# A change to a kernel

A Trainium2 kernel in raw Bass. Each change is traced through the code before it is run; then its result is given, and at the end why.

## The inputs

From the reference program:

~~~python
D_MODEL = 1024
BATCH = 1
SEQ = 1024
DEPTH = 2
N_MIXERS = 2
N_LAYERS_A = (DEPTH + 1) // 2
N_LAYERS_B = DEPTH // 2
CHUNK = 64
EPS = 1e-6
GDN_HEADS = 8
GDN_DK = 128
GDN_DV = 128
GDN_CONV = 4
GDN_QK = GDN_HEADS * GDN_DK
GDN_V = GDN_HEADS * GDN_DV
GDN_QKV = 2 * GDN_QK + GDN_V
GDN_IN = 2 * GDN_QK + 2 * GDN_V + 2 * GDN_HEADS
GLA_HEADS = 4
GLA_DK = D_MODEL // 2 // GLA_HEADS
GLA_DV = D_MODEL // GLA_HEADS
GLA_GATE_RANK = 16
GLA_TAU = 16.0
GLA_K = GLA_HEADS * GLA_DK
GLA_V = GLA_HEADS * GLA_DV
GLA_IN = 2 * GLA_K + 2 * GLA_V + GLA_GATE_RANK
D_FF = 2816
FFN_CONV = 3
kernel_name = "hybrid_gdn_gla_convglu_sandwich"
_drawn_inputs = setup_inputs
def setup_inputs(seed: int = 0) -> dict:
    key = jax.random.key(seed)
    ks = jax.random.split(key, 20)
    f32 = jnp.float32
    nrm = lambda k, shape, scale: jax.random.normal(k, shape, f32) * scale
    gain = lambda k, shape: 1.0 + 0.05 * jax.random.normal(k, shape, f32)
    dt = jnp.exp(jax.random.uniform(ks[4], (N_LAYERS_A, GDN_HEADS), f32,
                                    np.log(1e-3), np.log(1e-1)))
    return {
        "x": jax.random.normal(ks[0], (BATCH, SEQ, D_MODEL), f32),
        "gdn_w_in": nrm(ks[1], (N_LAYERS_A, D_MODEL, GDN_IN), D_MODEL ** -0.5),
        "gdn_conv_w": nrm(ks[2], (N_LAYERS_A, GDN_CONV, GDN_QKV), GDN_CONV ** -0.5),
        "gdn_a_log": jnp.log(jax.random.uniform(ks[3], (N_LAYERS_A, GDN_HEADS), f32, 1.0, 16.0)),
        "gdn_dt_bias": dt + jnp.log(-jnp.expm1(-dt)),
        "gdn_o_norm": gain(ks[5], (N_LAYERS_A, GDN_DV)),
        "gdn_w_out": nrm(ks[6], (N_LAYERS_A, GDN_V, D_MODEL), GDN_V ** -0.5),
        "gla_w_in": nrm(ks[7], (N_LAYERS_B, D_MODEL, GLA_IN), D_MODEL ** -0.5),
        "gla_w_gate_up": nrm(ks[8], (N_LAYERS_B, GLA_GATE_RANK, GLA_K), GLA_GATE_RANK ** -0.5),
        "gla_gate_bias": nrm(ks[9], (N_LAYERS_B, GLA_K), 0.1),
        "gla_o_norm": gain(ks[10], (N_LAYERS_B, GLA_DV)),
        "gla_w_out": nrm(ks[11], (N_LAYERS_B, GLA_V, D_MODEL), GLA_V ** -0.5),
        "mix_pre_norm": gain(ks[12], (DEPTH, D_MODEL)),
        "mix_post_norm": gain(ks[13], (DEPTH, D_MODEL)),
        "ffn_pre_norm": gain(ks[14], (DEPTH, D_MODEL)),
        "ffn_post_norm": gain(ks[15], (DEPTH, D_MODEL)),
        "ffn_w_up": nrm(ks[16], (DEPTH, D_MODEL, 2 * D_FF), D_MODEL ** -0.5),
        "ffn_conv_w": nrm(ks[17], (DEPTH, FFN_CONV, 2 * D_FF), FFN_CONV ** -0.5),
        "ffn_w_down": nrm(ks[18], (DEPTH, D_FF, D_MODEL), D_FF ** -0.5),
    }
def setup_inputs(seed=0):
    import zlib
    import numpy as np
    out = dict(_drawn_inputs(seed))
    spreads = {}
    factors = {}
    for name, (base, spread) in spreads.items():
        noise = np.random.default_rng([zlib.crc32(name.encode()), seed]).standard_normal(out[name].shape)
        drawn = base * np.exp(spread * noise) if base else spread * noise
        out[name] = __import__('jax').numpy.asarray(drawn.astype(out[name].dtype))
    for name, factor in factors.items():
        out[name] = (out[name] * factor).astype(out[name].dtype)
    return out
~~~

## The kernel

This version passes the check below. Parts that the changes do not touch are left out, as marked.

~~~python
import math
from contextlib import ExitStack
import concourse.bass as bass
from concourse import mybir
P = 128
T = 1024
D = 1024
KT = D // P
NT = T // P
HALF = 512
EPS = 1e-6
F32 = mybir.dt.float32
# ... lines 13 to 50 left out
class FirstWeight:
# ... lines 52 to 61 left out
    def high(self, act):
        act.wait_ge(self.s_raw, 16)
        act.activation(self.w_hi[:, :], self.raw[:, :], ACT.Copy).then_inc(self.s_hi, 1)
# ... lines 65 to 74 left out
def ffn(nc, ctx, layer, w_up, conv_w, w_down, x_hi, x_lo, acc, ahead):
# ... lines 76 to 93 left out
    s_silu = sem("gate_activated")
# ... lines 95 to 132 left out
    def gpsimd(pool):
        def split(g, c):
            pool.wait_ge(s_hi, 6 * g + c + 1)
            k = slot(c)
            pool.tensor_tensor(w_lo[k][:, :], raw[k][:, :], w_hi[k][:, :].bitcast(F32), ALU.subtract) \
                .then_inc(s_lo, 1)
# ... lines 139 to 142 left out
    def scalar(act):
        def high(g, c):
            act.wait_ge(s_raw[slot(c)], 16 * turn(g, c) + 16)
            if isinstance(g, int):
                if c >= RING:
                    act.wait_ge(s_up, c - RING + 1)
            elif c in (3, 4):
                act.wait_ge(s_bank, 2 * NT * g)
            else:
                act.wait_ge(s_up, 4 * g + (0, 1, 2, None, None, 3)[c])
            act.activation(w_hi[slot(c)][:, :], raw[slot(c)][:, :], ACT.Copy).then_inc(s_hi, 1)
        def silu(g, j):
            act.wait_ge(s_conv, 4 * g + 2 * j + 1)
            act.activation(gate[:, :], gate[:, :], ACT.Silu).then_inc(s_silu, 1)
# ... lines 157 to 181 left out
    def add_down(dve, g, start, stop):
        for b in range(start, stop):
            dve.wait_ge(s_bank, 2 * NT * g + b + 1)
            part = acc[:, b // 2, (b % 2) * HALF:(b % 2 + 1) * HALF]
            dve.tensor_tensor(part, down_ps[b % 4][:, :], part, ALU.add).then_inc(s_free, 1)
    def add_tile(dve, c, s):
        for half in range(2):
            dve.wait_ge(s_bank, 2 * NT * (GROUPS - 1) + 2 * c + half + 1)
            part = acc[:, bass.ds(c, 1), half * HALF:(half + 1) * HALF].rearrange("p a d -> p (a d)")
            dve.tensor_tensor(part, down_ps[2 * s + half][:, :], part, ALU.add).then_inc(s_free, 1)
    def vector(dve):
        def conv(g, k, out, down=None):
# ... lines 194 to 205 left out
            dve.scalar_tensor_tensor(out=out[:, 2:T], in0=src[:, 0:T - 2], scalar=w[:, 0, 0:1],
                                     in1=out[:, 2:T], op0=ALU.mult, op1=ALU.add).then_inc(s_conv, 1)
        def hidden(g, j, down=None):
# ... lines 209 to 212 left out
            dve.wait_ge(s_silu, 2 * g + j + 1)
# ... lines 214 to 275 left out
    return dict(sync=sync, gpsimd=gpsimd, scalar=scalar, vector=vector, tensor=tensor, down_tile=down_tile,
                add_tile=add_tile, added=s_free, added_before=4 + 2 * NT * (GROUPS - 1),
                turned=[p[:, :].rearrange("p (k t) -> p k t", k=KT) for p in up_ps], squares=gate)
def token_pass(nc, tag, consts, x_in, x_out, post_gain, pre_gain, x_hi, x_lo, acc=None, lead=None,
               mixed=None, w_out=None):
    ident, eps = consts["ident"], consts["eps"]
    ctx = ExitStack()
    with ctx:
# ... lines 284 to 292 left out
        turned = lead["turned"] if lead else [ps(f"{n_}turned{i}", [P, KT, P]) for i in range(2)]
# ... lines 294 to 304 left out
        if w_out is not None:
# ... lines 306 to 317 left out
            s_m = sem("m_product_done")
# ... lines 319 to 329 left out
        def steps(engine, step, unrolled=False):
# ... lines 331 to 391 left out
        def _(act):
            def mixed_high(i, s):
                act.wait_ge(s_oraw[s], 16 * i + 16)
                if not first(i):
                    act.wait_ge(s_m, i * 2 + s - 1)
                act.activation(o_hi[s][:, :, :], o_raw[s][:, :, :], ACT.Copy).then_inc(s_ohi, 1)
            def m_deviation(i, s):
                if w_out is not None:
                    act.wait_ge(s_m, i * 2 + s + 1)
# ... lines 401 to 406 left out
                act.activation(std[s][:, 0:1], ss[s][:, 0:1], ACT.Sqrt, scale=1.0 / D,
                               bias=eps[:, 0:1]).then_inc(s_mstd, 1)
            def x_deviation(i, s):
# ... lines 410 to 415 left out
                act.activation(std[1 - s][:, 1:2], ss[1 - s][:, 1:2], ACT.Sqrt, scale=1.0 / D,
                               bias=eps[:, 0:1]).then_inc(s_xstd, 1)
# ... lines 418 to 465 left out
        def _(dve):
            def step(i, s, lags):
                if lead and 0 in lags and not (isinstance(i, int) and 2 * i + s >= NT - 1):
                    lead["add_tile"](dve, i * 2 + s + 1, 1 - s)
                if post_gain is not None and 0 in lags:
# ... lines 471 to 479 left out
                    dve.tensor_tensor(xn[s][:, :], xn[s][:, :], xt[s][:, :], ALU.add).then_inc(s_xn, 1)
# ... lines 481 to 506 left out
        def _(pe):
            def weights_arrive():
                for kt in range(KT):
                    pe.wait_ge(s_wlo[kt % 2], kt // 2 + 1)
                    for s in range(2):
# ... lines 512 to 515 left out
                        if kt == KT - 1:
                            last.then_inc(s_m, 1)
# ... lines 518 to 521 left out
            def step(i, s, lags):
                if w_out is not None and 0 in lags and not first(i):
# ... lines 524 to 528 left out
                    last.then_inc(s_m, 1)
# ... lines 530 to 544 left out
def constants(nc, ctx):
# ... lines 546 to 549 left out
    eps = sb("eps", [P, 1])
# ... lines 551 to 577 left out
def first_pass(nc, consts, x_in, pre_gain, x_hi, x_lo):
    ident, eps = consts["ident"], consts["eps"]
    ctx = ExitStack()
    with ctx:
        sb, ps = buffers(nc, ctx)
        sem = semaphores(nc, ctx, "first_")
        RINGS = 4
# ... lines 585 to 589 left out
        turned = [ps(f"first_turned{i}", [P, KT, P]) for i in range(RINGS)]
# ... lines 591 to 608 left out
        def _(act):
            def deviation(c):
# ... lines 611 to 615 left out
                act.activation(std[:, c:c + 1], ss[:, c:c + 1], ACT.Sqrt, scale=1.0 / D,
                               bias=eps[:, 0:1]).then_inc(s_std, 1)
            def high(c):
                act.wait_ge(s_turn, c + 1)
                act.activation(x_hi[:, :, c * P:(c + 1) * P], turned[c % RINGS][:, :, :], ACT.Copy).then_inc(s_hi, 1)
            deviation(0)
            deviation(1)
            for c in range(NT):
                if c + 2 < NT:
                    deviation(c + 2)
                high(c)
        @block.vector
        def _(dve):
# ... lines 629 to 638 left out
            def low(c):
                at = slice(c * P, (c + 1) * P)
                dve.wait_ge(s_hi, c + 1)
                dve.tensor_tensor(x_lo[:, :, at], turned[c % RINGS][:, :, :], x_hi[:, :, at].bitcast(F32),
# ... lines 643 to 650 left out
        def _(pe):
            for c in range(NT):
# ... lines 653 to 655 left out
                for kt in range(KT):
                    last = pe.transpose(turned[c % RINGS][:, kt, :], xs[c % RINGS][:, kt * P:(kt + 1) * P],
# ... lines 658 to 680 left out
def mixer_tail(nc, sem, eps, ident, w_out, mixed, x_in, x_out, post_gain, pre_gain, x_hi, x_lo, x_raw, early, w_hi, w_lo, w_raw,
               acc, rows, scratch, part_ps, late_ps, turned, follows):
    E = len(acc)
# ... lines 684 to 692 left out
    s_m, s_add = sem("m_product_done"), sem("m_parts_added")
# ... lines 694 to 698 left out
    def tokens(t):
        return slice(t * P, (t + 1) * P)
    def halves(half):
# ... lines 702 to 708 stand in the diff
    class Sync:
        @staticmethod
        def weight(sp, kt):
# ... lines 712 to 735 left out
    class Scalar:
# ... lines 737 to 753 left out
        def passes(act):
            def m_deviation(t):
                act.wait_ge(*((s_add, 2 * t + 2) if t < E else (s_m, t + 1)))
# ... lines 757 to 759 left out
                act.activation(xn[t % 2], m_of(t), ACT.Square, accum_out=ss[:, t:t + 1])
                act.drain()
                act.activation(std[:, t:t + 1], ss[:, t:t + 1], ACT.Sqrt, scale=1.0 / D,
                               bias=eps[:, 0:1]).then_inc(s_mstd, 1)
            def x_deviation(t):
                act.wait_ge(s_xn, t + 1)
                act.activation(xs[t % 2], xn[t % 2], ACT.Square, accum_out=ss[:, NT + t:NT + t + 1])
                act.drain()
                act.activation(std[:, NT + t:NT + t + 1], ss[:, NT + t:NT + t + 1], ACT.Sqrt, scale=1.0 / D,
                               bias=eps[:, 0:1]).then_inc(s_xstd, 1)
            def x_high(t):
                act.wait_ge(s_turn, t + 1)
                act.activation(x_hi[:, :, tokens(t)], turned[t % 2], ACT.Copy).then_inc(s_xhi, 1)
            for t in range(NT + 2):
                if t <= E:
# ... lines 775 to 779 left out
                if E < t < NT:
                    m_deviation(t)
                if t == NT - 2:
                    follows.high(act)
# ... lines 784 to 794 left out
    class Vector:
        @staticmethod
        def last_low(dve, source, kt, half, count):
            dve.wait_ge(s_lhi, count)
            dve.tensor_tensor(x_lo[:, kt, halves(half)], source[:, halves(half)],
                              x_hi[:, kt, halves(half)].bitcast(F32), ALU.subtract).then_inc(s_llo, 1)
        @staticmethod
        def passes(dve):
            def add(t):
                dve.wait_ge(s_m, t + 1)
                for half in range(2):
                    dve.tensor_tensor(acc[t][:, halves(half)], m_ps(t)[:, halves(half)], acc[t][:, halves(half)],
                                      ALU.add).then_inc(s_add, 1)
            def m_normed(t):
                dve.wait_ge(s_mstd, t + 1)
                dve.reciprocal(rms[:, t:t + 1], std[:, t:t + 1])
# ... lines 811 to 815 left out
                dve.tensor_tensor(xn[t % 2], xn[t % 2], xt[t % 2], ALU.add).then_inc(s_xn, 1)
# ... lines 817 to 821 left out
                                         op0=ALU.mult, op1=ALU.mult).then_inc(s_xs, 1)
            def x_low(t):
                dve.wait_ge(s_xhi, t + 1)
# ... lines 825 to 835 stand in the diff
                    x_normed(t - 1)
                if t >= 2:
                    x_low(t - 2)
                if E < t < NT:
                    m_normed(t)
    class Tensor:
        units = early * 2 * (E + 1)
# ... lines 843 to 847 left out
        def parts(pe, some):
            for n in some:
# ... lines 850 to 856 left out
                last = Tensor.product(pe, part_ps, t, half, kt, kt == 0, t < E and kt == early - 1)
                if t < E and kt == early - 1:
                    last.then_inc(s_part, 1)
        @staticmethod
        def late(pe, t, half):
            for kt in range(early, KT):
                last = Tensor.product(pe, m_ps(t), t, half, kt, t < E and kt == early, kt == KT - 1)
            if half:
                last.then_inc(s_m, 1)
        @staticmethod
        def passes(pe):
            def turn(t):
                pe.wait_ge(s_xs, t + 1)
                if t >= 2:
                    pe.wait_ge(s_free, t - 1)
                for kt in range(KT):
# ... lines 873 to 889 stand in the diff
                    for kt in range(early):
                        Tensor.product(pe, m_ps(t), t, half, kt, kt == 0, False)
                        if kt == early // 2 and turned_tiles <= t - 2:
# ... lines 893 to 901 left out
def gdn(nc, consts, w_in, w_gates, conv_w, a_log, dt_bias, o_gain, x_hi, x_lo, x_raw, mixed, cum_rows, w_out, x_in, x_out,
        post_gain, pre_gain, follows):
    ident, upper, ones, eps = consts["ident"], consts["upper"], consts["ones"], consts["eps"]
    ctx = ExitStack()
    with ctx:
# ... lines 907 to 916 left out
        qT, kT, vT = (sb(f"g_{x}T", [P, T]) for x in "qkv")
# ... lines 918 to 924 left out
        from_start = chunks("fromstart")
# ... lines 926 to 935 left out
        wTn = chunks("wTn")
        qdT = chunks("qdT")
# ... lines 938 to 952 left out
        ssk, stdk, rsk, ssq, stdq, rq = (sb(f"g_{x}", [P, NT]) for x in ("ssk", "stdk", "rsk", "ssq", "stdq", "rq"))
# ... lines 954 to 968 left out
        pm = ps("g_pm", [P, T])
        pt = ps("g_pt", [P, 2 * T])
# ... lines 971 to 976 left out
        def by_chunk(x, at=0):
            return x[:, at:at + T].rearrange("p (c t) -> p c t", c=NT)
# ... lines 979 to 989 left out
        s_conv, s_silu = sem("conv_done"), sem("conv_activated")
# ... lines 991 to 996 left out
        s_kk, s_at = sem("key_products_done"), sem("coupling_matrix_made")
        s_near, s_back, s_first = sem("near_blocks_copied"), sem("near_inverse_turned"), sem("near_inverse_spread")
        s_qtok, s_qsq = sem("queries_by_token_in_psum"), sem("query_squares_made")
        s_qss, s_qstd = sem("query_squares_summed"), sem("query_norms_made")
# ... lines 1001 to 1005 left out
        s_qd = sem("queries_decayed")
# ... lines 1007 to 1021 left out
        tail = mixer_tail(nc, sem, eps, ident, w_out, mixed, x_in, x_out, post_gain, pre_gain, x_hi, x_lo, x_raw, L,
# ... lines 1023 to 1026 left out
        def peeled(h):
            return isinstance(h, int) and h == 0
        def final(h):
            return isinstance(h, int) and h == H - 1
# ... lines 1031 to 1044 left out
        def _(sp):
# ... lines 1046 to 1068 left out
            def body(h):
                for k in (1, 2) if final(h) else (1, 2, 3, 4):
                    sp.wait_ge(s_lo, begun(h, k - SLOTS))
                    load(h, k)
                    if k == 1 and not final(h):
# ... lines 1074 to 1076 left out
            def after(h):
                free = [((s_a, halves(L, 1, 1)),), ((s_dx, 2 * H),), ((s_conv, 3 * L + 2),),
                        ((s_t, 2 * J * L + 2), (s_qd, H)), ((s_conv, 3 * L + 3), (s_a, halves(L, 2, 1)))]
# ... lines 1080 to 1099 left out
        def _(pool):
# ... lines 1101 to 1106 left out
            def split(h, k):
                pool.wait_ge(s_hi, begun(h, k))
                s = slot(k)
                pool.tensor_tensor(w_lo[s][:, :], raw[s][:, :], w_hi[s][:, :].bitcast(F32), ALU.subtract) \
                    .then_inc(s_lo, 1)
# ... lines 1112 to 1116 left out
            def near_blocks(h):
                pool.drain()
                pool.wait_ge(s_at, h + 1)
# ... lines 1120 to 1131 left out
                                   ALU.mult).then_inc(s_first, 1)
            split(0, -1)
            split(0, 0)
# ... lines 1135 to 1144 stand in the diff
                coupling(h, 2)
                if not peeled(h):
                    pool.wait_ge(s_kdp, 8 * h)
# ... lines 1148 to 1150 left out
                if final(h):
                    PoolTail.weight(pool, 0)
                pool.tensor_tensor(kb[:, :, :], kt[:, :, :], wide(hg[:, G_CUM_EXP, :]), ALU.mult).then_inc(s_kb, 1)
                if not final(h):
                    split(h, 4)
# ... lines 1156 to 1168 left out
        def _(act):
            def high(h, k):
                s = slot(k)
                act.wait_ge(s_raw[s], 16 * (2 * h + (k + 1) // 2) + 16)
                if not (peeled(h) and k < 1):
                    act.wait_ge(s_a, halves(h, k - SLOTS, 1))
                act.activation(w_hi[s][:, :], raw[s][:, :], ACT.Copy).then_inc(s_hi, 1)
            def evict(h, k, half):
                cols = slice(half * HALF, (half + 1) * HALF)
                if k == 0 and not peeled(h):
                    act.wait_ge(s_g, h)
                act.wait_ge(s_a, halves(h, k, half))
                if k == 3 or (final(h) and k == 2):
                    if half == 0 and not peeled(h):
                        act.wait_ge(s_ost, 16 * h)
                    act.activation(zc[:, cols], pa[:, cols], ACT.Silu).then_inc(s_u, 1)
                    return
                out = u[1] if k in (0, 2) else u[0]
                ins = act.activation(out[:, pad + half * HALF:pad + (half + 1) * HALF], pa[:, cols], ACT.Copy)
                if k in (0, 1):
                    row = taps[:, bass.ds(3 * h + 2 * k, 1), :]
                    ins = act.activation((qT, vT)[k][:, cols], pa[:, cols], ACT.Copy, scale=row[:, 0, pad:pad + 1])
                ins.then_inc(s_u, 1)
            def silu(x, count):
                act.wait_ge(s_conv, count)
                act.activation(x[:, :], x[:, :], ACT.Silu).then_inc(s_silu, 1)
            def decay_exps(h):
# ... lines 1196 to 1198 left out
                if not peeled(h):
                    act.wait_ge(s_qd, h)
                act.activation(from_start[:, :, :], by_chunk(columns), ACT.Exp).then_inc(s_dx, 1)
            def key_squares(h):
# ... lines 1203 to 1205 left out
                act.activation(aT[:, :, :], by_chunk(pm), ACT.Square).then_inc(s_ksq, 1)
                if not peeled(h):
                    act.wait_ge(s_kb, h)
                act.activation(kt[:, :, :], by_chunk(pm), ACT.Copy).then_inc(s_kc, 1)
            def key_deviation(h):
                act.wait_ge(s_kss, h + 1)
                act.activation(stdk[:, :], ssk[:, :], ACT.Sqrt, bias=eps[:, 0:1]).then_inc(s_kstd, 1)
# ... lines 1213 to 1220 left out
                        7: lambda: ScalarTail.keep(act, 1, 0)}
            def scan(h, projects, scans):
                beside = {} if projects else tail_beside()
                if projects:
# ... lines 1225 to 1244 stand in the diff
                act.drain()
            def output_squares(h):
                act.activation(inv[:, :, :], on[:, :, :], ACT.Square).then_inc(s_sqo, 1)
            def output_deviation(h):
                act.wait_ge(s_sso, h + 1)
                act.activation(stdo[:, :], sso[:, :], ACT.Sqrt, scale=1.0 / P, bias=eps[:, 0:1]) \
                    .then_inc(s_stdo, 1)
            def output_norm(h):
                act.wait_ge(s_rso, h + 1)
                for c in range(NT):
                    ins = act.activation(on[:, c, :], on[:, c, :], ACT.Copy, scale=rso[:, c:c + 1])
                ins.then_inc(s_on, 1)
            def m1_copies(h, n):
                for a in range(2):
                    part = slice(4 * a, 4 * a + 4)
                    act.wait_ge(s_m1p, 2 * J * h + 2 * n + a + 1)
                    if n < J - 1:
                        out, psum = m1[:, part, :], by_chunk(pm)[:, part, :]
                    else:
                        out, psum = m1[:, part, 0:P // 2], by_chunk(pm)[:, part, 0:P // 2]
                    act.activation(out, psum, ACT.Copy).then_inc(s_m1, 1)
            def scale_values(h):
                act.wait_ge(s_vtok, h + 1)
                for c in range(NT):
                    ins = act.activation(vb[:, c, :], by_chunk(pm)[:, c, :], ACT.Copy, scale=stdk[:, c:c + 1])
                ins.then_inc(s_vb, 1)
# ... lines 1271 to 1284 stand in the diff
                if final(h):
                    ScalarTail.weight(act, 0)
                    ScalarTail.weight(act, 1)
                m1_copies(h, 2)
                evict(h, 2, 1)
                if not final(h):
                    high(h, 4)
# ... lines 1292 to 1295 left out
                if final(h):
                    ScalarTail.mixed_tile(act, 0)
                if not final(h):
                    evict(h, 3, 0)
                    silu(kT, 3 * h + 4)
                act.wait_ge(s_w, h + 1)
                act.activation(wTn[:, :, :], by_chunk(pm), ACT.Copy, scale=-1.0).then_inc(s_wn, 1)
                if not final(h):
# ... lines 1304 to 1310 stand in the diff
                act.wait_ge(s_gy, 1)
                act.activation(g_den[:, :, :], g_den[:, :, :], ACT.Exp)
                act.activation(g_abs[:, :, :], g_abs[:, :, :], ACT.Exp, scale=-1.0)
                act.drain()
                act.activation(g_abs[:, :, :], g_abs[:, :, :], ACT.Ln, bias=consts["ones"][:, 0:1]).then_inc(s_gx, 1)
# ... lines 1316 to 1322 left out
            high(0, -1)
            high(0, 0)
            gate_exps()
            evict(0, -1, 0)
            evict(0, -1, 1)
            silu(kT, 1)
# ... lines 1329 to 1334 left out
            def after(h):
                scan(h, False, True)
                output_copy(h - 1)
                output_squares(h - 1)
                ScalarTail.keep(act, 1, 1)
                output_deviation(h - 1)
                output_norm(h - 1)
# ... lines 1342 to 1355 left out
        def _(dve):
            def conv(x, source, tap_row, landed, some):
                w = taps[:, bass.ds(tap_row, 1), :]
                for n in some:
# ... lines 1360 to 1365 left out
                    else:
                        ins = dve.scalar_tensor_tensor(out=x[:, :], in0=source[:, tap:tap + T],
                                                       scalar=w[:, 0, tap:tap + 1], in1=x[:, :],
                                                       op0=ALU.mult, op1=ALU.add)
                        if n == pad:
                            ins.then_inc(s_conv, 1)
            def conv_q(h, some):
                conv(qT, u[1], 3 * h, halves(h, 0, 1), some)
            def conv_v(h, some):
                conv(vT, u[0], 3 * h + 2, halves(h, 1, 1), some)
            def conv_next_k(h, some):
                if not final(h):
                    conv(kT, u[1], 3 * h + 4, halves(h, 2, 1), some)
            def update_state(h, c):
# ... lines 1380 to 1384 left out
                else:
                    dve.scalar_tensor_tensor(out=state[:, :], in0=state[:, :], scalar=chunk_decay[:, c:c + 1],
                                             in1=added, op0=ALU.mult, op1=ALU.add).then_inc(s_state, 1)
# ... lines 1388 to 1407 left out
            def key_sums(h):
                dve.wait_ge(s_ksq, h + 1)
                dve.tensor_reduce(out=ssk[:, :], in_=aT[:, :, :], axis=AX_X, op=ALU.add).then_inc(s_kss, 1)
# ... lines 1411 to 1422 left out
            def coupling_matrix(h):
                dve.drain()
                dve.wait_ge(s_kk, h + 1)
                dve.tensor_tensor(aT[:, :, :], by_chunk(pm), decay[:, :, :], ALU.mult).then_inc(s_at, 1)
# ... lines 1427 to 1443 left out
            def near_rows(h, some):
                a, x = eights(lane_a), eights(lane_x)
                for r in some:
# ... lines 1447 to 1451 left out
                    dve.tensor_reduce(out=x[:, :, r, 0:r], in_=product, axis=AX_X, op=ALU.add, negate=True)
            def near_joined(h, second):
# ... lines 1454 to 1462 left out
                if not second:
                    dve.tensor_tensor(product, rows(a[:, n:B, 0:n]), columns(x[:, 0:n, 0:n]), ALU.mult)
                    dve.drain()
                    dve.tensor_reduce(out=y, in_=product, axis=AX_X, op=ALU.add)
                else:
                    dve.tensor_tensor(product, rows(x[:, n:B, n:B]), columns(y), ALU.mult)
                    dve.drain()
                    dve.tensor_reduce(out=x[:, n:B, 0:n], in_=product, axis=AX_X, op=ALU.add, negate=True)
# ... lines 1471 to 1482 left out
            def scan(h, projects, scans):
                beside = {}
                if projects:
# ... lines 1486 to 1501 left out
            def output_sums(h):
                dve.wait_ge(s_sqo, h + 1)
                dve.tensor_reduce(out=sso[:, :], in_=inv[:, :, :], axis=AX_X, op=ALU.add)
                dve.drain()
                dve.tensor_tensor(sso[:, :], sso[:, :], rq[:, :], ALU.mult)
                dve.drain()
                dve.tensor_tensor(sso[:, :], sso[:, :], rq[:, :], ALU.mult).then_inc(s_sso, 1)
            def output_norm(h):
                dve.wait_ge(s_stdo, h + 1)
                dve.reciprocal(rso[:, :], stdo[:, :])
                dve.drain()
                dve.tensor_tensor(rso[:, :], rso[:, :], rq[:, :], ALU.mult).then_inc(s_rso, 1)
            def output_gate(h):
                dve.wait_ge(s_oT, h + 1)
                dve.scalar_tensor_tensor(out=zc[:, :], in0=pm[:, :], scalar=gain[:, 0:1], in1=zc[:, :],
                                         op0=ALU.mult, op1=ALU.mult).then_inc(s_og, 1)
            def join(h, n):
                for a in range(2):
                    part = slice(a * 4, a * 4 + 4)
                    dve.drain()
                    dve.wait_ge(s_x, 2 * J * h + 2 * n + a + 1)
                    x = pt[:, a * T:(a + 1) * T].rearrange("p (m c t) -> p m c t", m=2, c=4)
                    if n == J - 1:
                        low, high = slice(0, P // 2), slice(P // 2, P)
                        dve.tensor_tensor(invT[low, part, high], invT[low, part, high], x[low, 1, :, high],
                                          ALU.subtract).then_inc(s_t, 1)
                        continue
                    was, wasT = (inv, invT) if n else (first, firstT)
# ... lines 1530 to 1543 stand in the diff
                conv_v(h, (2, 3))
                dve.wait_ge(s_qstd, h + 1)
                dve.reciprocal(rq[:, :], stdq[:, :])
                dve.drain()
                dve.tensor_scalar(rq[:, :], rq[:, :], float(P) ** -0.5, None, ALU.mult)
                dve.tensor_copy(chunk_decay[:, :], hg[:, G_CHUNK, :])
                join(h, 1)
                join(h, 2)
                dve.wait_ge(s_g, h + 1)
                dve.tensor_tensor(attn[:, :, :], by_chunk(pm), decay[:, :, :], ALU.mult).then_inc(s_ap, 1)
                conv_next_k(h, range(GDN_TAPS))
                if not final(h):
                    key_chain(h + 1)
            def lane_sets():
                dve.tensor_reduce(out=in_half[:, 0:1], in_=masks[:, 1, :], axis=AX_X, op=ALU.add)
                dve.tensor_reduce(out=in_quarter[:, :], in_=ident[:, :].rearrange("p (q x) -> p q x", q=4),
                                  axis=AX_X, op=ALU.add)
# ... lines 1561 to 1563 left out
                dve.tensor_scalar(in_half[:, 1:2], in_half[:, 0:1], -1.0, 1.0, ALU.mult, ALU.add)
            def make_gates():
# ... lines 1566 to 1574 left out
                dve.tensor_tensor(g_y[:, :, :], a_logits, dt[:, :].unsqueeze(2).to_broadcast([P, H, NT]), ALU.add)
# ... lines 1576 to 1579 left out
                dve.scalar_tensor_tensor(out=g_y[:, :, :], in0=g_y[:, :, :], scalar=0.0, in1=g_abs[:, :, :],
                                         op0=ALU.max, op1=ALU.add)
                dve.tensor_scalar(g_den[:, :, :], g_den[:, :, :], 1.0, None, ALU.add)
# ... lines 1583 to 1606 left out
            def after(h):
                scan(h, False, True)
                output_sums(h - 1)
                output_norm(h - 1)
                dve.wait_ge(s_oT, h)
                for half in range(2):
                    at = slice(half * HALF, (half + 1) * HALF)
                    dve.scalar_tensor_tensor(out=zc[:, at], in0=pm[:, at], scalar=gain[:, 0:1], in1=zc[:, at],
# ... lines 1615 to 1621 left out
        def _(pe):
            def fill(h, *some):
                for n in some:
                    if final(h) and n >= 24:
# ... lines 1626 to 1639 left out
            def scan_value(h, c):
# ... lines 1641 to 1648 left out
                pe.matmul(out, wTn[:, c, :], state[:, :], start=False, stop=True).then_inc(s_vnp, 1)
            def scan_output(h, c):
                out = pt[:, c * P:(c + 1) * P]
                if c:
                    pe.matmul(out, qdT[:, c, :], state[:, :], start=True, stop=False)
# ... lines 1654 to 1661 left out
            def turn(source):
                for c in range(NT):
                    last = pe.transpose(by_chunk(pm)[:, c, :], source[:, c, :], ident[:, :])
                return last
            def keys_by_token(h):
                pe.wait_ge(s_silu, 3 * h + 1)
                if not peeled(h):
                    pe.wait_ge(s_wn, h)
                turn(by_chunk(kT)).then_inc(s_ktok, 1)
            def key_products(h):
                pe.wait_ge(s_kc, h + 1)
                for c in range(NT):
                    at = slice(c * P, (c + 1) * P)
                    last = pe.matmul(pm[:, at], kT[:, at], kT[:, at], start=True, stop=True)
# ... lines 1676 to 1682 stand in the diff
                turn(on).then_inc(s_oT, 1)
            def query_key_products(h):
                for c in range(NT):
                    at = slice(c * P, (c + 1) * P)
                    last = pe.matmul(pm[:, at], kT[:, at], qT[:, at], start=True, stop=True)
                last.then_inc(s_g, 1)
            def values_by_token(h):
                pe.wait_ge(s_silu, 3 * h + 3)
                pe.wait_ge(s_ap, h + 1)
                turn(by_chunk(vT)).then_inc(s_vtok, 1)
            low, high = slice(0, P // 2), slice(P // 2, P)
            def coupled(h, n):
                pe.wait_ge(s_ct, J * h + n + 1)
                x = inv if n else first
                for a in range(2):
                    if n:
                        pe.wait_ge(s_t, 2 * J * h + 2 * n - 1 + a)
                    for c in range(4 * a, 4 * a + 4):
                        out = by_chunk(pm)[:, c, :]
# ... lines 1702 to 1706 left out
            def joined(h, n):
                xT = invT if n else firstT
                for a in range(2):
                    pe.wait_ge(s_m1, 2 * J * h + 2 * n + a + 1)
                    for c in range(4):
                        at = a * T + c * P
                        i = 4 * a + c
                        if n == J - 1:
                            last = pe.matmul(pt[:, at + HALF + P // 2:at + HALF + P], m1[:, i, :],
                                             xT[:, i, high], start=True, stop=True)
# ... lines 1717 to 1721 left out
            def w_product(h):
# ... lines 1723 to 1725 left out
                for c in range(NT):
                    last = pe.matmul(pm[:, c * P:(c + 1) * P], kb[:, c, :], invT[:, c, :], start=True, stop=True)
                last.then_inc(s_w, 1)
            def prepare(h):
                def some(*fills):
                    if not peeled(h):
                        fill(h, *fills)
# ... lines 1733 to 1750 stand in the diff
                some(21, 22)
                coupled(h, 2)
                some(23)
# ... lines 1754 to 1761 left out
                if not final(h):
# ... lines 1763 to 1783 left out
            def first_scan():
# ... lines 1785 to 1790 left out
                decay_rows()
                fill(0, *range(0, 6))
                keys_by_token(0)
# ... lines 1794 to 1807 stand in the diff
                    first_scan()
                else:
                    scan(h)
# ... lines 1811 to 1833 left out
def gla(nc, consts, w_in, w_small, w_up, bias, o_gain, x_hi, x_lo, x_raw, mixed, w_out, x_in, x_out, post_gain,
        pre_gain, follows):
    ident, eps, masks = consts["ident"], consts["eps"], consts["masks"]
# ... lines 1837 to 1841 left out
    with ctx:
# ... lines 1843 to 1857 left out
        qT, kT, bh, attn, tmp, qd, kd = (sb("l_" + x, [P, T]) for x in ("qT", "kT", "bh", "attn", "tmp", "qd", "kd"))
# ... lines 1859 to 1868 left out
        pm = ps("l_pm", [P, T])
        pt = ps("l_pt", [P, 2 * T])
        lowT_ps = pm[0:GLA_RANK, :]
        scratch = [sb(f"l_{x}", [P, 2 * NT]) for x in ("ss", "std", "rms")]
        def by_chunk(x):
            return x[:, :].rearrange("p (c t) -> p c t", c=NT)
# ... lines 1875 to 1904 left out
        tail = mixer_tail(nc, sem, eps, ident, w_out, mixed, x_in, x_out, post_gain, pre_gain, x_hi, x_lo, x_raw, early,
# ... lines 1906 to 1908 left out
        def peeled(h):
            return isinstance(h, int) and h == 0
        def final(h):
            return isinstance(h, int) and h == L
# ... lines 1913 to 1920 left out
        def _(sp):
# ... lines 1922 to 1933 left out
            sp.dma_start(b[:, :], bias).then_inc(s_in, 16)
# ... lines 1935 to 1965 left out
        def _(pool):
            def split(h, k):
                pool.wait_ge(s_hi, GLA_TILES * h + k + 1)
                s = k % SLOTS
                pool.tensor_tensor(w_lo[s][:, :], raw[s][:, :], w_hi[s][:, :].bitcast(F32), ALU.subtract) \
                    .then_inc(s_lo, 1)
# ... lines 1972 to 1990 left out
        def _(act):
            def high(h, k):
                act.wait_ge(s_raw[k % SLOTS], 16 * (3 * h + k // 2) + 16)
                if not (peeled(h) and k < SLOTS):
                    act.wait_ge(s_a, HALVES * h + 2 * (k - SLOTS) + 2)
                act.activation(w_hi[k % SLOTS][:, :], raw[k % SLOTS][:, :], ACT.Copy).then_inc(s_hi, 1)
            def evict(h, n):
                act.wait_ge(s_a, HALVES * h + n + 1)
                cols = slice(n % 2 * HALF, (n % 2 + 1) * HALF)
                out = (qT, kT, *vT, *r)[n // 2]
                act.activation(out[:, cols], pa[:, cols], ACT.Copy,
                               scale=float(GLA_DK) ** -0.5 if n < 2 else 1.0).then_inc(s_u, 1)
                if n % 2 and not (final(h) and n // 2 + SLOTS >= GLA_TILES):
                    high(h, n // 2 + SLOTS)
# ... lines 2005 to 2016 left out
            def output_squares(h):
                act.wait_ge(s_o, 8 * h + 8)
                act.activation(on[:, :, :], pt[:, :].rearrange("p (c d) -> p c d", c=NT), ACT.Square) \
                    .then_inc(s_sqo, 1)
# ... lines 2021 to 2036 left out
            def prepare(h):
# ... lines 2038 to 2054 left out
                act.activation(kt[:, :, :], by_chunk(pm), ACT.Copy).then_inc(s_kt, 1)
# ... lines 2056 to 2095 left out
        def _(dve):
            def update_state(h, c):
# ... lines 2098 to 2104 left out
                dve.scalar_tensor_tensor(out=out[:, :], in0=state[c % 2][:, :], scalar=cd[:, c:c + 1], in1=psum,
                                         op0=ALU.mult, op1=ALU.add).then_inc(s_state, 1)
            def gate_biased(h, half):
# ... lines 2108 to 2110 left out
                dve.tensor_scalar(y[:, cols], pa[:, cols], b[:, bass.ds(h, 1)], None, ALU.add).then_inc(s_y, 1)
# ... lines 2112 to 2152 left out
            def output_sums(h):
                dve.wait_ge(s_sqo, h + 1)
                dve.tensor_reduce(out=sso[:, :], in_=on[:, :, :], axis=AX_X, op=ALU.add).then_inc(s_sso, 1)
            def output_norm(h):
                dve.wait_ge(s_stdo, h + 1)
                dve.reciprocal(rso[:, :], stdo[:, :])
                dve.drain()
                dve.tensor_tensor(on[:, :, :], pt[:, :].rearrange("p (c d) -> p c d", c=NT),
                                  wide(rso[:, :], GLA_DV), ALU.mult).then_inc(s_on, 1)
# ... lines 2162 to 2246 left out
        def _(pe):
# ... lines 2248 to 2266 left out
            def scan_chunk(h, c):
# ... lines 2268 to 2280 left out
                pe.matmul(out, by_chunk(attn)[:, c, :], v[:, c, :], start=c == 0, stop=True).then_inc(s_o, 1)
# ... lines 2282 to 2330 left out
            def prepare(h):
# ... lines 2332 to 2346 left out
                turn(by_chunk(pm), by_chunk(kd)).then_inc(s_ktp, 1)
# ... lines 2348 to 2362 left out
def build_program(nc, x, gdn_w_in, gdn_w_gates, gdn_conv_w, gdn_a_log, gdn_dt_bias, gdn_o_gain, gdn_w_out,
# ... lines 2364 to 2368 left out
    with ExitStack() as ctx:
# ... lines 2370 to 2379 left out
        def feed_forward(stack, layer, ahead, x_in, x_out, pre_gain):
            with nc.sbuf_tensor(f"acc{layer}", [P, NT, D], F32) as acc:
# ... lines 2382 to 2451 left out
~~~

## The check

Each version is built for the chip and then run in the instruction-level simulator with its race detector on. The run must end, and the outputs must be finite and agree with the reference within bounds. A version can fail by a data race, a semaphore race, a deadlock, NaN or inf, wrong values, a read of memory that it has not written, or a refusal by the build. The simulator fills memory that was never written with NaN and refuses most reads of bytes that still belong to an earlier tile. The race detector takes semaphore waits and drains, with what follows from them, as order. Queue order serves between TensorE's matmuls and transposes, except in the row-tile case below; on another engine it does not order a compute instruction's write after an earlier compute instruction's read, whatever the distance. It also counts as data races, when nothing orders them, two engines on one PSUM bank and 32-partition quadrant, reads included; two matmuls from different row tiles of one tiling mode into one bank and quadrant; and two Pool instructions in which different Q7 cores both read or both write the same 16 partitions, the cores being counted from each operand's start partition. A wait on an engine's compute instruction covers its earlier compute instructions. Most reads of SBUF or PSUM bytes last written under another tensor's name are refused, padding included.

## Change 1, to the kernel above

~~~diff
--- before.py
+++ after.py
@@ -702,7 +702,7 @@
         return slice(half * HALF, (half + 1) * HALF)
     def m_ps(t):
         if t < E:
-            return (late_ps, *(x.rearrange("p k t -> p (k t)") for x in turned[::-1]))[t % 3]
+            return (late_ps, *(x.rearrange("p k t -> p (k t)") for x in turned[::-1]))[t if t < 3 else 1]
         return part_ps if (t - E) % 2 == 0 else late_ps
     def m_of(t):
         return acc[t] if t < E else m_ps(t)[:, :]
@@ -825,11 +825,10 @@
                 dve.tensor_tensor(x_lo[:, :, tokens(t)], turned[t % 2], x_hi[:, :, tokens(t)].bitcast(F32),
                                   ALU.subtract).then_inc(s_free, 1)
             dve.wait_ge(s_kept, 2 * E)
-            add(0)
+            for t in range(E):
+                add(t)
             dve.wait_ge(s_gain, 32)
             for t in range(NT + 2):
-                if t + 1 < E:
-                    add(t + 1)
                 if t <= E:
                     m_normed(t)
                 if 0 <= t - 1 < NT:
@@ -873,17 +872,17 @@
                     last = pe.transpose(turned[t % 2][:, kt, :], xs[t % 2][:, kt * P:(kt + 1) * P], ident[:, :])
                 last.then_inc(s_turn, 1)
             pe.wait_ge(s_wlo, KT)
-            for t in range(E + 1):
+            for t in (*range(min(E, 3)), E, *range(3, E)):
                 pe.wait_ge(s_llo, (KT - early) * (1 if t < NT // 2 else 2))
                 if 3 <= t < E:
-                    pe.wait_ge(s_add, 2 * (t - 2))
+                    pe.wait_ge(s_add, 2 * (t - 1))
                 for half in range(2):
                     Tensor.late(pe, t, half)
             turned_tiles = 0
             for t in range(E + 1, NT):
                 pe.wait_ge(s_olo, t + 1)
                 if t == E + 1:
-                    pe.wait_ge(s_add, 2 * E)
+                    pe.wait_ge(s_add, 2)
                 else:
                     pe.wait_ge(s_post, t - 1)
                 for half in range(2):
@@ -1135,10 +1134,13 @@
             def body(h):
                 split(h, 1)
                 near_blocks(h)
+                if peeled(h):
+                    split(h, 2)
                 spread(h, 0)
                 spread(h, 1)
                 coupling(h, 0)
-                split(h, 2)
+                if not peeled(h):
+                    split(h, 2)
                 if not final(h):
                     split(h, 3)
                 coupling(h, 1)
@@ -1225,20 +1227,15 @@
                     beside = {0: lambda: high(h, 1),
                               1: lambda: evict(h, 0, 0),
                               3: lambda: (evict(h, 0, 1), high(h, 2)),
-                              5: lambda: evict(h, 1, 0),
-                              6: lambda: silu(qT, 3 * h + 2)}
+                              5: lambda: evict(h, 1, 0)}
                 for n in range(NT):
                     if scans:
                         act.wait_ge(s_vnp, 8 * (h - 1) + n + 1)
                         act.activation(vn[n % 2][:, :], pt[:, T:T + P], ACT.Copy).then_inc(s_vn, 1)
+                    if n == 0 and projects and not peeled(h):
+                        evict(h - 1, 3, 1)
                     if n in beside:
                         beside[n]()
-                if projects:
-                    act.wait_ge(s_qtok, h + 1)
-                    act.activation(wTn[:, :, :], by_chunk(pm), ACT.Square).then_inc(s_qsq, 1)
-                    evict(h, 1, 1)
-                    if not final(h):
-                        high(h, 3)
             def output_copy(h):
                 act.wait_ge(s_kdp, 8 * h + 8)
                 act.activation(on[:, :, :], by_chunk(pt), ACT.Copy).then_inc(s_oc, 1)
@@ -1271,14 +1268,19 @@
             def prepare(h):
                 if not peeled(h):
                     output_copy(h - 1)
+                    output_squares(h - 1)
+                silu(qT, 3 * h + 2)
+                evict(h, 1, 1)
                 m1_copies(h, 0)
-                if not peeled(h):
-                    output_squares(h - 1)
-                act.wait_ge(s_qss, h + 1)
-                act.activation(stdq[:, :], ssq[:, :], ACT.Sqrt, bias=eps[:, 0:1]).then_inc(s_qstd, 1)
                 if not peeled(h):
                     output_deviation(h - 1)
                     output_norm(h - 1)
+                act.wait_ge(s_qtok, h + 1)
+                act.activation(wTn[:, :, :], by_chunk(pm), ACT.Square).then_inc(s_qsq, 1)
+                if not final(h):
+                    high(h, 3)
+                act.wait_ge(s_qss, h + 1)
+                act.activation(stdq[:, :], ssq[:, :], ACT.Sqrt, bias=eps[:, 0:1]).then_inc(s_qstd, 1)
                 evict(h, 2, 0)
                 m1_copies(h, 1)
                 silu(vT, 3 * h + 3)
@@ -1304,7 +1306,6 @@
                     key_squares(h + 1)
                     decay_exps(h + 1)
                     key_deviation(h + 1)
-                    evict(h, 3, 1)
             def gate_exps():
                 act.wait_ge(s_rates, 32)
                 act.activation(rate[:, :], rate[:, :], ACT.Exp)
@@ -1530,14 +1531,14 @@
                     dve.tensor_tensor(inv[:, part, :], was[:, part, :], x[:, 0], ALU.subtract)
                     dve.tensor_tensor(invT[:, part, :], wasT[:, part, :], x[:, 1], ALU.subtract).then_inc(s_t, 1)
             def prepare(h):
+                if not peeled(h):
+                    output_sums(h - 1)
+                    output_norm(h - 1)
+                join(h, 0)
+                dve.wait_ge(s_silu, 3 * h + 2)
+                dve.tensor_tensor(qdT[:, :, :], by_chunk(qT), from_start[:, :, :], ALU.mult).then_inc(s_qd, 1)
                 dve.wait_ge(s_qsq, h + 1)
                 dve.tensor_reduce(out=ssq[:, :], in_=wTn[:, :, :], axis=AX_X, op=ALU.add).then_inc(s_qss, 1)
-                if not peeled(h):
-                    output_sums(h - 1)
-                dve.tensor_tensor(qdT[:, :, :], by_chunk(qT), from_start[:, :, :], ALU.mult).then_inc(s_qd, 1)
-                join(h, 0)
-                if not peeled(h):
-                    output_norm(h - 1)
                 conv_v(h, (1,))
                 if not peeled(h):
                     output_gate(h - 1)
@@ -1676,7 +1677,6 @@
                 last.then_inc(s_kk, 1)
             def queries_by_token(h):
                 pe.wait_ge(s_silu, 3 * h + 2)
-                pe.wait_ge(s_at, h + 1)
                 turn(by_chunk(qT)).then_inc(s_qtok, 1)
             def output_turn(h):
                 pe.wait_ge(s_on, h + 1)
@@ -1733,18 +1733,22 @@
                 if peeled(h):
                     fill(h, *range(16, 24))
                 pe.wait_ge(s_first, 2 * h + 2)
-                pe.wait_ge(s_qsq, h + 1)
+                pe.wait_ge(s_at, h + 1)
                 coupled(h, 0)
                 some(16)
                 if not peeled(h):
                     pe.wait_ge(s_oc, h)
                 joined(h, 0)
+                queries_by_token(h)
                 some(17, 18)
                 if not peeled(h):
+                    pe.wait_ge(s_qsq, h + 1)
                     output_turn(h - 1)
                 some(19)
                 if not peeled(h):
                     pe.wait_ge(s_og, h)
+                else:
+                    pe.wait_ge(s_qsq, h + 1)
                 coupled(h, 1)
                 some(20)
                 joined(h, 1)
@@ -1794,14 +1798,11 @@
                 fill(0, 6, 7)
                 key_products(0)
                 fill(0, *range(8, 16))
-                queries_by_token(0)
             def scan(h):
                 for c in range(NT):
                     scan_value(h - 1, c)
                     fill(h, 2 * c)
                     scan_output(h - 1, c)
-                    if c == NT - 1:
-                        queries_by_token(h)
                     fill(h, 2 * c + 1)
             def body(h):
                 if peeled(h):
~~~

### Trace

1. The diff, in order.
- `m_ps`: bank choice for tail tiles t >= 3, from `t % 3` to index 1.
- Tail DVE: all `add(t)` run before the norm loop.
- Tail PE: the late order becomes 0, 1, 2, E, 3..E-1. Tile t >= 3 waits `s_add` for 2(t-1), and tile E+1 waits `s_add` for 2.
- Pool: `split(h, 2)` is earlier for head 0.
- ScalarE `scan`: the query silu, query squares, `evict(h, 1, 1)` and `high(h, 3)` leave; `evict(h - 1, 3, 1)` enters at n = 0.
- ScalarE `prepare`: those steps are placed there, `output_squares` is earlier, and `evict(h, 3, 1)` leaves the end.
- DVE `prepare`: output sums and norm, `join(h, 0)`, `qdT`, then the query sums.
- PE: `queries_by_token` moves behind `joined(h, 0)`; the `s_at` and `s_qsq` waits move.

2. `m_ps`. The tuple is (late_ps, turned[1], turned[0]). Tiles 0, 1, 2 keep their places. Tile 3 moves from late_ps to turned[1], which tile 1 held. Its wait is `2 * (3 - 1)` = 4, so `add(0)` and `add(1)` are done. Overwriting tile 1 is therefore covered. Tile 4, if there is one, also gets turned[1] with a wait for 6, which covers `add(2)` but not `add(3)`.

3. Tile E+1 goes to late_ps, since (t-E)%2 = 1. Under the new map only tile 0 used late_ps, and `s_add` >= 2 means both halves of `add(0)` are done. That reduced wait holds. Tile E uses part_ps, whose earlier contents for tiles below E were kept before the tail.

4. Does `add(t)` still wait for its own tile? DVE has `dve.wait_ge(s_m, t + 1)`, and PE has `if half: last.then_inc(s_m, 1)` in `late`, one count per tile in issue order. For E = 2 the PE order is 0, 1, 2, and for E = 3 it is 0, 1, 2, 3, so the counts match. For E = 4 the order is 0, 1, 2, 4, 3. `s_m` reads 1, 2, 3 after tiles 0 to 2 and 4 after tile E = 4; only 5 stands for tile 3. `add(3)` waits for 4. It is released by the other tile, while tile 3's matmuls may be unissued or running in turned[1].

5. Could another wait hold `add(3)`? The DVE loop is `for t in range(E): add(t)`. Before `add(3)` it has only `add(2)`, with s_m >= 3. PE's wait before tile 3 is s_add >= 4, already given by `add(1)`. Nothing makes DVE wait for tile 3's two halves. DVE reads turned[1] while PE writes the same two banks: an unordered read and write, and a bank conflict by the PSUM page of the Trainium skill, which asks for a guard by bank and quadrant. On timing, `add(3)` is released by tile E and can overlap the last tile, so the two can meet; with no order the detector needs no exact overlap.

6. Is E at least 4 anywhere? The `acc` lists are in left-out lines. In GDN, `ScalarTail.keep(act, 1, 0)` and `keep(act, 1, 1)` as the last keeps suggest E = 2. The branch `if 3 <= t < E` exists before the change and is dead for E <= 3. The new `range(3, E)` and `t if t < 3 else 1` also act only for E >= 4. These strongly suggest that the GLA call has E >= 4, most likely 4, but this is not printed.

7. Other tail users. `m_deviation(t)` for t < E waits `s_add` of 2t+2, counted in DVE order, which is unchanged. `m_deviation(E)` waits s_m of E+1, reached after all tiles up to E. `turn(0)` overwrites turned[0] after `s_xs`, which DVE raises after every add. No cycle: adds depend on the keeps and on late tiles, and late tiles on earlier adds.

8. GDN ScalarE scan, h = 1, n = 0: the vn copy comes first, then `evict(0, 3, 1)`, then `high(1, 1)`. PE issues `scan_value(0, 0)` before `fill(1, 0)`, so a fill that waits for that eviction cannot block the vn copy. `s_u` order stays (h-1,3,1), (h,0,0), (h,0,1), (h,1,0), (h,1,1). For the last head, `evict(H-2, 3, 1)` also happens. In `after`, `projects` is false, and the final head evicted its gate at k = 2. zc half 1 is read only after the later `s_on` and `s_oT` chain, so it is written in time.

9. ScalarE `prepare`: `output_copy` ends with `act.drain()`, so the squares read finished `on`. `inv` is rewritten by the squares after s_kdp 8h, which PE raises after its previous use of `inv`. `output_norm` rewrites `on` only after s_rso, which follows s_stdo, s_sso and s_sqo: the square's read is ordered.

10. DVE: `output_sums` reads `inv`, then `join(h, 0)` drains before writing it. `qdT` waits `s_silu` 3h+2; ScalarE made `from_start` earlier in its own queue. PE's old reads of `qdT` precede the `s_x` which `join` waited for. `rq` is rewritten after the output sums and norm, in order.

11. PE pm: `coupled(h, 0)` now waits `s_at`, so DVE has read the key products. `joined(h, 0)` waits both `s_m1` counts, so `queries_by_token` may overwrite pm. The next pm write waits `s_qsq` in both the peeled and the other case. Cycle test: ScalarE reaches `s_qtok` after `output_norm`, whose DVE part precedes `join`; PE reaches the turn through m1 copies issued earlier. `high(h, 3)` then releases Pool's `split(h, 3)` and `coupling(h, 1)`, used by PE only afterwards. No cycle. wTn as scratch is written after PE's scan reads.

12. Head 0: fills 16..23 precede `coupled(0, 0)`. Fill 20 needs pa half 1, freed by `evict(0, 1, 1)`, which needs only `silu(qT, 2)` and fill 15. Pool's `split(0, 2)` follows `near_blocks` and needs `high(0, 2)` from the scan. This closes.

13. Weighing: the GDN rearrangement traces clean on the printed lines. The tail has a counter whose meaning shifted: with E >= 4, `add(3)` is released by tile E. The first failure expected is an unordered PE write against the DVE read of turned[1]. The remaining doubt is the hidden length of `acc`; with E <= 3 the version would probably pass.

Verdict before the run: it fails with a data race (chance of passing: 25 in 100).

### Result

The version failed with a data race.

~~~text
PsumBankConflict: PSUM bank conflict (core 0): DVE READ(g_pt) and the earlier PE WRITE(g_pt) both use PSUM bank 6, partitions 0-31, and nothing orders them: the earlier instruction is PE instruction #3152 and engine DVE is only synchronized with PE instructions through #3149.
Prior Instruction I-3783 :  PE Matmult out=[dt.float32@g_pt_set+1024:[[2048, 128], [1, 512]]] in=[dt.float32r@g_outhi7_369_set:[[1024, 128], [1, 512]], dt.float32r@x_lo_set+7552:[[8192, 128], [1, 128]]] start_tensor_calc=False stop_tensor_calc=True tile_size=(128, 128) tile_position=(0, 0) 
Current Instruction I-2009 : DVE TensorTensor wait:S[g_m_product_done]>=4 out=[dt.float32@g_kb_set:[[1024, 128], [1, 512]]] in=[dt.float32@g_pt_set+1024:[[2048, 128], [1, 512]], dt.float32@g_kb_set:[[1024, 128], [1, 512]]] op=AluOpType.add  update:S[g_m_parts_added]++1
~~~

## Trying a fix

Steps 4 and 5 found this: the DVE wait for 4 is `add(3)`, and PE #3152 at `x_lo_set+7552` (7 * 1024 + 384) is tile 3. The repair needs `t + 2` from tile 3. Step 2's tile 4 gap, for larger E, needs `2 * t`.

~~~diff
--- before.py
+++ after.py
@@ -802,5 +802,5 @@
         def passes(dve):
             def add(t):
-                dve.wait_ge(s_m, t + 1)
+                dve.wait_ge(s_m, t + 1 if t < 3 else t + 2)
                 for half in range(2):
                     dve.tensor_tensor(acc[t][:, halves(half)], m_ps(t)[:, halves(half)], acc[t][:, halves(half)],
@@ -876,5 +876,5 @@
                 pe.wait_ge(s_llo, (KT - early) * (1 if t < NT // 2 else 2))
                 if 3 <= t < E:
-                    pe.wait_ge(s_add, 2 * (t - 1))
+                    pe.wait_ge(s_add, 2 * (t - 1 if t == 3 else t))
                 for half in range(2):
                     Tensor.late(pe, t, half)
~~~

With E = 4, `add(3)` now waits for the fifth count of `s_m`, which tile 3's second half raises. PE's wait before tile 3 needs only `add(1)`, so no cycle forms. Tile 4's stronger wait acts only if E exceeds 4. `m_deviation(E)` already waits for all five counts. The remaining risk is a second fault later in the tail or in the GLA layer, whose lists are left out; it weighs less than the closed fault. Chance of passing: 83 in 100.

The patched version passed the check.

The run confirms that the patched version passes; it was not run on a chip. The wait of `t + 2` cures the fault and keeps the new order of the tiles. The hunk for tile 4 was not tested alone and rests on the left-out length of `acc`: with E = 4 it does nothing. With E = 4, issuing tile 3 before E on PE should also serve, but takes back that reordering; it was not run.

## Why change 1 failed

The check's rule on two engines in one PSUM bank and quadrant decides it: a wait must cover the write that it guards. Before the change the order 0 to E made `t + 1` name tile t itself. A chip would be exposed too: DVE may read an unfinished sum, and the Trainium skill's PSUM page reports wrong data and an error for such a meeting. Chip: not run.

The trace in hindsight. The forecast before the first run was right, and by the real cause. Step 4 decided it, and step 5 rightly found nothing else that holds the read.

Step 6 is false in "suggest E = 2" for GDN. Its inference that "the GLA call" has E of at least 4 is unsupported: the failing call is GDN's, and the runs do not show E for GLA. The message names `g_pt`, `g_kb` and `g_m_product_done`, so GDN has E of at least 4. That step guessed from left-out lines. The runs do not show whether E exceeds 4 anywhere, so step 2's gap for tile 4 is real in the code but not shown to be reached.

Step 3 on `part_ps` and step 12 on the fills also rested on left-out lines. The patched version's pass leaves the GDN reordering without a fault in the simulator.

To carry over. When a change reorders the tiles a producer finishes, recount which tile each semaphore value stands for, and compare every `t + 1` style wait on that counter with the new order.
